# A change to a kernel

A Trainium2 kernel in Tile for eight cores. Each change is traced through the code before it is run; then its result is given, and at the end why.

## The reference

~~~python
import jax, jax.numpy as jnp
from jax import lax
import numpy as np
D_MODEL = 2048
BATCH = 1
SEQ = 512
DEPTH = 1
D_RWKV = D_MODEL // 2
D_POOL = D_MODEL - D_RWKV
HEAD_SIZE = 64
N_HEADS = D_RWKV // HEAD_SIZE
DECAY_LORA = 64
ICLR_LORA = 64
VRES_LORA = 32
POOL_WINDOWS = (2, 4, 8, 16)
N_POOL_GROUPS = len(POOL_WINDOWS)
POOL_GROUP_DIM = D_POOL // N_POOL_GROUPS
D_PLE = 256
N_SHIFT = 3 * D_RWKV + DECAY_LORA + ICLR_LORA
N_IN = N_SHIFT + D_RWKV + 2 * D_POOL
RMS_EPS = 1e-6
GN_EPS = 64e-5
KK_EPS = 1e-12
kernel_name = "hybrid_rwkv7_multiscale_pool_trunk"
def rms_norm(x, g):
    xf = x.astype(jnp.float32)
    y = xf * lax.rsqrt(jnp.mean(xf * xf, axis=-1, keepdims=True) + RMS_EPS)
    return (y * g.astype(jnp.float32)).astype(x.dtype)
def token_shift(s):
    return jnp.pad(s, ((0, 0), (1, 0), (0, 0)))[:, :-1]
def wkv7_scan(r, w, k, v, kk, a):
    B, T, H, N = r.shape
    def step(S, inp):
        r_t, w_t, k_t, v_t, kk_t, a_t = inp
        sa = jnp.einsum('bhvk,bhk->bhv', S, -kk_t)
        S = (S * w_t[:, :, None, :]
             + sa[..., None] * (kk_t * a_t)[:, :, None, :]
             + v_t[..., None] * k_t[:, :, None, :])
        y_t = jnp.einsum('bhvk,bhk->bhv', S, r_t)
        return S, y_t
    xs = tuple(jnp.moveaxis(t, 1, 0) for t in (r, w, k, v, kk, a))
    S0 = jnp.zeros((B, H, N, N), jnp.float32)
    _, ys = lax.scan(step, S0, xs)
    return jnp.moveaxis(ys, 0, 1)
def head_group_norm(y, w, b):
    B, T, H, N = y.shape
    mean = jnp.mean(y, axis=-1, keepdims=True)
    var = jnp.mean(jnp.square(y - mean), axis=-1, keepdims=True)
    yn = (y - mean) * lax.rsqrt(var + GN_EPS)
    return yn.reshape(B, T, H * N) * w.astype(jnp.float32) + b.astype(jnp.float32)
def causal_multiscale_pool(u):
    B, T, _ = u.shape
    ug = u.astype(jnp.float32).reshape(B, T, N_POOL_GROUPS, POOL_GROUP_DIM)
    c = jnp.cumsum(ug, axis=1)
    pos = jnp.arange(1, T + 1, dtype=jnp.float32)
    means = []
    for g, win in enumerate(POOL_WINDOWS):
        cg = c[:, :, g]
        prev = jnp.pad(cg, ((0, 0), (win, 0), (0, 0)))[:, :T]
        cnt = jnp.minimum(pos, jnp.float32(win))
        means.append((cg - prev) / cnt[None, :, None])
    mean = jnp.stack(means, axis=2)
    return mean - ug
def setup_float32(seed: int = 0) -> dict:
    key = jax.random.key(0)
    ks = jax.random.split(key, 24)
    f32 = jnp.float32
    nrm = lambda k, s, sc: jax.random.normal(k, s, f32) * sc
    L = DEPTH
    return {
        "x": nrm(ks[0], (BATCH, SEQ, D_MODEL), 1.0),
        "p": nrm(ks[1], (DEPTH, BATCH, SEQ, D_PLE), 1.0),
        "norm_g": 1.0 + nrm(ks[2], (L, D_MODEL), 0.02),
        "w_in": nrm(ks[3], (L, D_MODEL, N_IN), D_MODEL ** -0.5),
        "mu": jax.random.uniform(ks[4], (L, N_SHIFT), f32),
        "w0": jax.random.uniform(ks[5], (L, D_RWKV), f32, minval=-6.0, maxval=1.0),
        "w_up": nrm(ks[6], (L, DECAY_LORA, D_RWKV), 0.1 * DECAY_LORA ** -0.5),
        "a0": nrm(ks[7], (L, D_RWKV), 0.1),
        "a_up": nrm(ks[8], (L, ICLR_LORA, D_RWKV), 0.1 * ICLR_LORA ** -0.5),
        "v0": nrm(ks[9], (L - 1, D_RWKV), 0.1),
        "v_down": nrm(ks[10], (L - 1, D_RWKV, VRES_LORA), D_RWKV ** -0.5),
        "v_up": nrm(ks[11], (L - 1, VRES_LORA, D_RWKV), 0.5 * VRES_LORA ** -0.5),
        "k_k": 0.85 + nrm(ks[12], (L, D_RWKV), 0.02),
        "k_a": 1.0 + nrm(ks[13], (L, D_RWKV), 0.02),
        "r_k": nrm(ks[14], (L, N_HEADS, HEAD_SIZE), 0.1),
        "ln_w": 1.0 + nrm(ks[15], (L, D_RWKV), 0.02),
        "ln_b": nrm(ks[16], (L, D_RWKV), 0.01),
        "w_pool": nrm(ks[17], (L, N_POOL_GROUPS, POOL_GROUP_DIM, POOL_GROUP_DIM), POOL_GROUP_DIM ** -0.5),
        "pool_scale": 0.5 + nrm(ks[18], (L, D_POOL), 0.05),
        "w_out": nrm(ks[19], (L, D_MODEL, D_MODEL), D_MODEL ** -0.5),
        "w_ple": nrm(ks[20], (L, D_PLE, D_MODEL), D_PLE ** -0.5),
        "w_pg": nrm(ks[21], (L, D_MODEL, D_MODEL), D_MODEL ** -0.5),
        "b_pg": nrm(ks[22], (L, D_MODEL), 0.01),
        "final_g": 1.0 + nrm(ks[23], (D_MODEL,), 0.02),
    }
def reference_float32(x, p, norm_g, w_in, mu, w0, w_up, a0, a_up, v0, v_down, v_up, k_k, k_a, r_k,
              ln_w, ln_b, w_pool, pool_scale, w_out, w_ple, w_pg, b_pg, final_g):
    B, T, _ = x.shape
    dt = x.dtype
    f32 = jnp.float32
    v_first = None
    o1 = D_RWKV
    o2 = 2 * D_RWKV
    o3 = 3 * D_RWKV
    o4 = o3 + DECAY_LORA
    for i in range(DEPTH):
        h = rms_norm(x, norm_g[i])
        z = jnp.einsum('btd,dn->btn', h, w_in[i])
        zs = z[..., :N_SHIFT]
        g_rwkv = z[..., N_SHIFT:N_SHIFT + D_RWKV]
        u = z[..., N_SHIFT + D_RWKV:N_SHIFT + D_RWKV + D_POOL]
        g_pool = z[..., N_SHIFT + D_RWKV + D_POOL:]
        zs = zs + (token_shift(zs) - zs) * mu[i]
        r = zs[..., :o1]
        k = zs[..., o1:o2]
        v = zs[..., o2:o3]
        wd = zs[..., o3:o4]
        ad = zs[..., o4:]
        w_loglog = -jax.nn.softplus(-(w0[i] + jnp.tanh(wd) @ w_up[i])) - 0.5
        decay = jnp.exp(-jnp.exp(w_loglog.astype(f32)))
        a = jax.nn.sigmoid(a0[i] + ad @ a_up[i])
        if i == 0:
            v_first = v
        else:
            nu = jax.nn.sigmoid(v0[i - 1] + (v @ v_down[i - 1]) @ v_up[i - 1])
            v = v + (v_first - v) * nu
        kk = (k * k_k[i]).astype(f32).reshape(B, T, N_HEADS, HEAD_SIZE)
        kk = kk / jnp.maximum(jnp.linalg.norm(kk, axis=-1, keepdims=True), KK_EPS)
        k = k * (1.0 + (a - 1.0) * k_a[i])
        rh = r.astype(f32).reshape(B, T, N_HEADS, HEAD_SIZE)
        kh = k.astype(f32).reshape(B, T, N_HEADS, HEAD_SIZE)
        vh = v.astype(f32).reshape(B, T, N_HEADS, HEAD_SIZE)
        ah = a.astype(f32).reshape(B, T, N_HEADS, HEAD_SIZE)
        wh = decay.reshape(B, T, N_HEADS, HEAD_SIZE)
        y = wkv7_scan(rh, wh, kh, vh, kk, ah)
        y = head_group_norm(y, ln_w[i], ln_b[i])
        bonus = jnp.sum(rh * kh * r_k[i].astype(f32), axis=-1, keepdims=True) * vh
        y_rwkv = (y + bonus.reshape(B, T, D_RWKV)).astype(dt) * jax.nn.silu(g_rwkv)
        d = causal_multiscale_pool(u).astype(dt)
        y_pool = jnp.einsum('btgc,gcd->btgd', d, w_pool[i]).reshape(B, T, D_POOL)
        y_pool = y_pool * pool_scale[i] * jax.nn.silu(g_pool)
        y_mix = jnp.concatenate([y_rwkv, y_pool], axis=-1)
        x = x + jnp.einsum('btc,cd->btd', y_mix, w_out[i])
        gate = jax.nn.sigmoid(jnp.einsum('btd,de->bte', x, w_pg[i]) + b_pg[i])
        x = x + gate * jnp.einsum('btq,qd->btd', p[i], w_ple[i])
    return rms_norm(x, final_g)
_drawn_inputs = setup_float32
def setup_float32(seed=0):
    import zlib
    import numpy as np
    out = dict(_drawn_inputs(seed))
    spreads = {}
    factors = {'norm_g': 3.573,
     'w_up': 52.104,
     'a0': 3.607,
     'a_up': 3.809,
     'k_k': 200.0,
     'k_a': 7.509,
     'ln_w': 64.0,
     'ln_b': 200.0,
     'pool_scale': 21.985,
     'b_pg': 200.0,
     'final_g': 23.773,
     'p': 8.0,
     'w_ple': 8.0,
     'w_pg': 8.0}
    for name, (base, spread) in spreads.items():
        noise = np.random.default_rng([zlib.crc32(name.encode()), seed]).standard_normal(out[name].shape)
        drawn = base * np.exp(spread * noise) if base else spread * noise
        out[name] = __import__('jax').numpy.asarray(drawn.astype(out[name].dtype))
    for name, factor in factors.items():
        out[name] = (out[name] * factor).astype(out[name].dtype)
    return out
def setup_inputs():
    return {k: jnp.asarray(v).astype(jnp.bfloat16) for k, v in setup_float32(0).items()}
def reference(**inputs):
    out = reference_float32(**{k: v.astype(jnp.float32) for k, v in inputs.items()})
    return jax.tree.map(lambda v: v.astype(jnp.bfloat16), out)
~~~

## The kernel

This version passes the check below. Parts that the changes do not touch are left out, as marked.

~~~python
import math
import ml_dtypes
import numpy as np
import concourse.bass as bass
from concourse import mybir
BF = mybir.dt.bfloat16
F32 = mybir.dt.float32
ACT = mybir.ActivationFunctionType
ALU = mybir.AluOpType
C8 = ("core_a", "core_b", "hbm")
SYNC = mybir.DependencyInfo(mybir.DependencyClass.Sync, mybir.DependencyReason.DATA)
def input_shard_spec():
# ... lines 13 to 33 left out
def _consts():
    i = np.arange(128)
    row, col = i[:, None], i[None, :]
# ... lines 37 to 44 left out
    for s in LEVELS:
        m = (row // (2 * s) == col // (2 * s)) & ((row // s) % 2 == 1) & ((col // s) % 2 == 0)
        parts["h%d" % s] = (m | (row == col)).astype(np.float32)
    parts["ones64"] = same.astype(np.float32) / 64.0
    for w in range(4):
        k = np.arange(128)[:, None]
        parts["sel%d" % w] = ((k < 16) & (k % 8 == 2 * w + col // 64)).astype(np.float32)
    parts["center"] = parts["ident"] - same.astype(np.float32) / 64.0
# ... lines 53 to 70 left out
def kernel(tc, ins, outs):
    nc = tc.nc
    V, S, G, P, Y = nc.vector, nc.scalar, nc.gpsimd, nc.tensor, nc.sync
    off, cst_np = _consts()
    ncst = cst_np.shape[1]
    cst_d = nc.inline_tensor(cst_np)
    band_d = nc.inline_tensor(_bands())
    out = outs[0]
    w_in = ins["w_in"][0].rearrange("(a p) n -> p a n", p=128)
    CS = 0.5 * math.exp(-0.5)
    with tc.sbuf_pool(name="sb", bufs=1) as sb, tc.sbuf_pool(name="wk", bufs=2) as wk, tc.psum_pool(
        name="ps", bufs=1
    ) as ps:
        def T(shape, dt, name):
            return sb.tile(shape, dt, name=name)
        def zt(name):
            return ps.tile([128, 512], F32, name=name, tag="z", bufs=2)
        def trt(name):
            return ps.tile([128, 1024], BF, name=name, tag="z", bufs=2)
# ... lines 90 to 96 stand in the diff
        yd = T([128, 18 * 512], BF, "yd")
        ygp = yd[:, 0:4096].rearrange("p (r t) -> p r t", r=8)
        dg = yd[:, 4096:].rearrange("p (r t) -> p r t", r=10)
        fing = yd[:, 0:8256].rearrange("p (w r f) -> p w r f", w=4, r=8)
        xg = hg[:].rearrange("p a t -> p (a t)").rearrange("p (w r a t) -> p w r a t", w=4, r=8, a=2)
# ... lines 102 to 108 stand in the diff
            def bcast(dst, src, **kw):
                sem = next(sem_iter)
                inc = cc.remote_dma_broadcast_einops(dst, src, remote_sem=sem, **kw)
                cc.wait_inc(sem, inc, acquire=[dst])
            order = tc.manual_schedule(engines={getattr(mybir.EngineType, e) for e in ("SP", "Pool", "PE")})
            order.__enter__()
# ... lines 115 to 124 stand in the diff
            def C(name, w=128):
                return cst[:, off[name] : off[name] + w]
            def wload(name, col, n=128, dep=None):
                w = sb.tile([128, 16, n], BF, name=name, tag="w", bufs=5)
                d = Y.dma_start(out=w[:], in_=w_in[:, :, bass.ds(col, n)])
                if dep is not None:
                    tc.add_manual_dep(d.ins, dep.ins.name, SYNC, reason="after h is ready")
                return w
            w_l = sb.tile([128, 16, 128], BF, name="w_l", tag="w", bufs=5)
            Y.dma_start(out=w_l[:], in_=w_in[:, :, 3072:3200])
            pid = Y.partition_id()
            pgrp = P.partition_id() >> 1
            prow = T([128, 128], BF, "prow")
            V.memset(prow[:], 0.0)
            Y.dma_start(
                out=prow[0:3, :], in_=ins["mu"][0, 0:3072].rearrange("(a n) -> a n", a=3)[:, bass.ds(pid * 128, 128)]
            )
            w_k = wload("w_k", pid * 128 + 1024)
            names = ["mu_r", "mu_k", "mu_v", "mu_l", "w0", "a0", "k_k", "k_a", "r_k", "ln_w", "ln_b", "pool_scale"]
            pi = {n: i for i, n in enumerate(names)}
            S.dma_start(out=prow[3:4, :], in_=ins["mu"][0:1, 3072:3200])
            for n in names[4:]:
                src = ins[n].rearrange("a b c -> a (b c)") if n == "r_k" else ins[n]
                (G if pi[n] < 9 else S).dma_start(out=prow[pi[n] : pi[n] + 1, :], in_=src[0:1, :])
# ... lines 149 to 160 stand in the diff
            gpp = bank[4][:].bitcast(BF)
# ... lines 162 to 188 stand in the diff
            wup = T([128, 128], BF, "wup")
            aup = T([128, 128], BF, "aup")
            V.memset(wup[64:128, :], 0.0)
            V.memset(aup[0:64, :], 0.0)
            S.dma_start(out=wup[0:64, :], in_=ins["w_up"][0])
            S.dma_start(out=aup[64:128, :], in_=ins["a_up"][0])
# ... lines 195 to 218 stand in the diff
            for kk in range(16):
                if kk == 15:
# ... lines 221 to 229 stand in the diff
            w_r = wload("w_r", pid * 128, 128, last)
            w_v = wload("w_v", pid * 128 + 2048, 128, last)
            Y.dma_start(out=cst[:, 384:], in_=cst_d[:, 384:])
# ... lines 233 to 235 left out
            def late(eng, dst, src):
                d = eng.dma_start(out=dst, in_=src)
                tc.add_manual_dep(d.ins, last.ins.name, SYNC, reason="after h is ready")
            band = T([128, 3, 128], BF, "band")
            late(Y, band[:].rearrange("p a b -> p (a b)"), band_d[bass.ds((pid >> 1) * 128, 128), :])
            wpl = T([128, 2, 128], BF, "wpl")
            late(Y, wpl[:], ins["w_pool"][0, 0].rearrange("(a p) n -> p a n", p=128))
            wo = T([128, 16, 256], BF, "wo")
            late(Y, wo[:], ins["w_out"][0].rearrange("(a p) n -> p a n", p=128))
            wple = T([128, 2, 256], BF, "wple")
            late(Y, wple[:], ins["w_ple"][0].rearrange("(a p) n -> p a n", p=128))
            bpg = T([128, 256], BF, "bpg")
            G.memset(bpg[:], 0.0)
            late(Y, bpg[0:1, :], ins["b_pg"][0:1, :])
            fgb = T([128, 256], BF, "fgb")
            late(Y, fgb[:], ins["final_g"][:].unsqueeze(0).broadcast_to([128, 256]))
            wpg = T([128, 16, 256], BF, "wpg")
            late(Y, wpg[:], ins["w_pg"][0].rearrange("(a p) n -> p a n", p=128))
            xT = T([128, 8, 2, 64], BF, "xT")
            S.copy(out=xT[:].rearrange("p (a j) b t -> p j b a t", a=2)[:, :, 0].rearrange("p j a t -> p j a t"),
                   in_=xp.rearrange("p (j b a t) -> p j b a t", j=4, b=2, a=2)[:, :, 0])
            S.copy(out=xT[:].rearrange("p (a j) b t -> p j b a t", a=2)[:, :, 1],
                   in_=xp.rearrange("p (j b a t) -> p j b a t", j=4, b=2, a=2)[:, :, 1])
            lnb = T([128, 1], F32, "lnb")
            G.memset(lnb[:], 8.0 * math.log(2.0))
            lblo = T([128, 1], BF, "lblo")
            G.memset(lblo[:], 0.0)
            smask = T([128, 8, 64], BF, "smask")
            G.memset(smask[:], 1.0)
            G.memset(smask[:, :, 0:1], 0.0)
            eP = T([128, 8, 65], F32, "eP")
            G.memset(eP[:, :, 0:1], 1.0)
            ar = T([128, 4, 2, 2, 128], BF, "ar")
            G.memset(ar[:], 0.0)
            b_tc = T([128, 4, 2, 128], BF, "b_tc")
            k_tc = T([128, 4, 2, 128], BF, "k_tc")
            G.memset(b_tc[:], 0.0)
            G.memset(k_tc[:], 0.0)
            wz = T([128, 4, 4, 64], BF, "wz")
            G.memset(wz[:], 0.0)
            Qp = T([128, 4, 3, 64], BF, "Qp")
            G.memset(Qp[:], 0.0)
            ST = T([128, 8, 128], BF, "ST")
            G.memset(ST[:, 0], 0.0)
            def zmm(acc, w, low=False, hooks={}):
                for kk in range(16):
                    if kk in hooks:
                        hooks[kk]()
                    if low and kk == 15:
                        for k0 in range(16):
                            P.matmul(
                                acc[:, 0:1], lhsT=w[:, KT[k0], :], rhs=hlg[:, 0, k0 : k0 + 1], start=False, stop=False
# ... lines 288 to 310 stand in the diff
            rkb = T([128, 128], BF, "rkb")
            def col(n):
                return pc[:, pi[n] : pi[n] + 1]
            def params():
                pp = bank[4][:].bitcast(BF)
                P.transpose(pp[:, 0:128], prow[:], C("ident"))
                V.tensor_copy(out=pc[:, 0:12], in_=pp[:, 0:12])
                V.tensor_scalar(out=pd[:, 0:4], in0=pc[:, 0:4], scalar1=-1.0, scalar2=1.0, op0=ALU.mult, op1=ALU.add)
                V.tensor_scalar(out=pd[:, 4:6], in0=pc[:, 4:6], scalar1=0.5, scalar2=None, op0=ALU.mult)
                V.tensor_scalar(out=pd[:, 6:7], in0=col("k_a"), scalar1=0.5, scalar2=None, op0=ALU.mult)
                V.tensor_scalar(out=pd[:, 7:8], in0=col("k_a"), scalar1=-0.5, scalar2=1.0, op0=ALU.mult, op1=ALU.add)
                V.tensor_scalar(out=pd[:, 8:9], in0=col("pool_scale"), scalar1=0.5, scalar2=None, op0=ALU.mult)
# ... lines 323 to 340 stand in the diff
                out=lt1[:, 1:512], in0=lzf[:, 0:511], scalar=pc[:, 3:4], in1=lt0[:, 1:512], op0=ALU.mult, op1=ALU.add
            )
            lb = T([128, 512], BF, "lb")
# ... lines 344 to 351 stand in the diff
            pw = bank[1]
            P.matmul(pw[:], lhsT=wup[:], rhs=lb[:], start=True, stop=True)
            pa = bank[2]
            P.matmul(pa[:], lhsT=aup[:], rhs=lb[:], start=True, stop=True)
            V.tensor_tensor(out=lblo[64:128, :], in0=lt1[64:128, 0:1], in1=lb[64:128, 0:1], op=ALU.subtract)
            pa0 = bank[3]
            P.matmul(pa0[:, 0:1], lhsT=aup[:], rhs=lb[:, 0:1], start=True, stop=False)
            P.matmul(pa0[:, 0:1], lhsT=aup[:], rhs=lblo[:], start=False, stop=True)
            sqk = T([128, 512], BF, "sqk")
            S.activation(out=sqk[:], in_=k_s[:], func=ACT.Square, scale=col("k_k"))
            ssk = bank[0]
            for w in range(4):
                P.matmul(
                    ssk[:, 2 * w : 2 * w + 2], lhsT=sqk[:, w * 128 : (w + 1) * 128], rhs=C("ones")[:, 0::64],
                    start=True, stop=True,
# ... lines 367 to 373 stand in the diff
            tha = T([128, 512], BF, "tha")
            S.activation(out=tha[:], in_=pa[:], func=ACT.Tanh, scale=0.5, bias=pd[:, 5:6])
            V.tensor_scalar(out=th[:], in0=th[:], scalar1=1.0, scalar2=None, op0=ALU.add)
            sc = wk.tile([128, 512], F32, name="sc", tag="th")
            V.tensor_tensor_scan(
                out=sc[:], data0=smask[:].rearrange("p c t -> p (c t)"), data1=th[:], initial=0.0,
                op0=ALU.mult, op1=ALU.add,
            )
            ff = T([128, 512], BF, "ff")
            S.activation(out=ff[:], in_=tha[:], func=ACT.Identity, scale=pd[:, 6:7], bias=pd[:, 7:8])
            km = T([128, 512], BF, "km")
            G.tensor_tensor(out=km[:], in0=k_s[:], in1=ff[:], op=ALU.mult)
            rhl = T([128, 16], BF, "rhl")
            rhT = T([16, 128], BF, "rhT")
            rn = bank[0]
            def norms():
                V.tensor_copy(out=rhl[:, 0:8], in_=rnt[:])
                V.tensor_tensor(out=rhl[:, 8:16], in0=rnt[:], in1=rhl[:, 0:8], op=ALU.subtract)
                rhp = bank[5][:].bitcast(BF)
                P.transpose(rhp[0:16, 0:128], rhl[:], C("ident"))
                V.tensor_copy(out=rhT[:], in_=rhp[0:16, 0:128])
            def spread():
                for w in range(4):
                    P.matmul(
# ... lines 398 to 404 stand in the diff
            eN = T([128, 512], F32, "eN")
            S.activation(out=eN[:], in_=sc[:], func=ACT.Exp, scale=CS)
            S.activation(out=eP[:, :, 1:65], in_=sc3, func=ACT.Exp, scale=-CS)
            kt_ = T([128, 512], BF, "kt_")
            G.tensor_tensor(out=kt_[:], in0=km[:], in1=eN[:], op=ALU.mult)
            aa = T([128, 512], BF, "aa")
            V.tensor_scalar(out=aa[:], in0=tha[:], scalar1=0.5, scalar2=0.5, op0=ALU.mult, op1=ALU.add)
            kkn = T([128, 512], BF, "kkn")
            V.scalar_tensor_tensor(out=kkn[:], in0=k_s[:], scalar=col("k_k"), in1=rn[:], op0=ALU.mult, op1=ALU.mult)
            b1 = T([128, 512], BF, "b1")
            V.tensor_tensor(out=b1[:], in0=kkn[:], in1=aa[:], op=ALU.mult)
            bt = T([128, 512], BF, "bt")
            V.tensor_tensor(out=bt[:], in0=b1[:], in1=eN[:], op=ALU.mult)
            al = T([128, 8, 64], BF, "al")
# ... lines 419 to 435 stand in the diff
            rkm = T([128, 512], BF, "rkm")
            G.tensor_tensor(out=rkm[:], in0=r_s[:], in1=km[:], op=ALU.mult)
            early.__exit__(None, None, None)
            pT = T([128, 2, 64], BF, "pT")
            ptp = bank[4][:].bitcast(BF)
            P.transpose(ptp[:, 0:128], ph[:], C("ident"))
            S.copy(out=pT[:].rearrange("p a t -> p (a t)"), in_=ptp[:, 0:128])
# ... lines 443 to 450 stand in the diff
            wp = T([128, 4, 2, 64], BF, "wp")
            alf = al[:].rearrange("p c t -> p (c t)")
            tp4, tp5 = bank[4][:].bitcast(BF), bank[5][:].bitcast(BF)
            for src, tp in ((alf, tp4[:, 0:512]), (bt, tp4[:, 512:1024]), (kt_, tp5[:, 0:512])):
                for w in range(4):
                    P.transpose(tp[:, w * 128 : (w + 1) * 128], src[:, w * 128 : (w + 1) * 128], C("ident"))
            S.copy(out=al_tb[:, :, :, 0, :], in_=tp4[:, 0:512].rearrange("p (w h f) -> p w h f", w=4, h=2))
            def pairm(n):
                return C(n).unsqueeze(1).broadcast_to([128, 2, 128])
            def two(t):
                return t.rearrange("p (h t) -> p h t", h=2)
            def hx(h, o=0):
                return slice(o + h * 128, o + (h + 1) * 128)
# ... lines 464 to 471 left out
            def gram(w, a):
                ws = slice(w * 128, (w + 1) * 128)
                g_ = bank[w] if a == 0 else zt("g_")
                for i, src in enumerate((bt, kt_)):
                    for h in range(2):
                        P.matmul(g_[:, hx(h, 256 * i)], lhsT=src[:, ws], rhs=ar[:, w, h, a], start=True, stop=True)
# ... lines 478 to 482 left out
                if a == 0:
                    V.tensor_tensor(out=R1[:, w], in0=R1[:, w], in1=pairm("ident"), op=ALU.add)
# ... lines 485 to 487 left out
            def first(w):
                xt_, av = bank[w][:, 0:128].bitcast(BF), bank[w][:, 256:384]
                for h in range(2):
                    P.transpose(xt_[:, hx(h)], Z[:, w, h], C("ident"))
# ... lines 492 to 521 left out
            def ops_m(w):
                for c in range(2):
                    o_ = bank[w][:, hx(c, 256)]
# ... lines 525 to 553 left out
            def y_norm(w):
# ... lines 555 to 558 left out
                for h in range(2):
                    o_ = yps[:, h * 64 : h * 64 + 64]
                    P.matmul(o_, lhsT=qb[:, w, h], rhs=ut[:, w, h], start=False, stop=False)
                    P.matmul(o_, lhsT=qk[:, w, h], rhs=vt[:, w, h], start=False, stop=False)
# ... lines 563 to 566 left out
                sqy = wk.tile([128, 128], BF, name="sqy", tag="sqy")
                ssy = wk.tile([128, 2], F32, name="ssy", tag="ssy")
                for h in range(2):
                    hs = slice(h * 64, h * 64 + 64)
                    S.activation(
                        out=sqy[:, hs], in_=yps[:, hs], func=ACT.Square, scale=0.125, accum_out=ssy[:, h : h + 1]
                    )
                V.tensor_scalar(out=ssy[:], in0=ssy[:], scalar1=64e-5, scalar2=None, op0=ALU.add)
                G.tensor_tensor(out=ssy[:], in0=ssy[:], in1=mhalf8[:, 0:2], op=ALU.pow)
                yn = wk.tile([128, 128], BF, name="yn", tag="yn")
                V.tensor_tensor(
                    out=yn[:].rearrange("p (h v) -> p h v", h=2), in0=yps.rearrange("p (h v) -> p h v", h=2),
                    in1=ssy[:].unsqueeze(2).broadcast_to([128, 2, 64]), op=ALU.mult,
# ... lines 580 to 582 left out
            def y_send(w):
                ws = slice(w * 128, (w + 1) * 128)
                ytp = bank[w][:, 256:512].bitcast(BF)
                P.transpose(ytp[:, 0:128], yns[w][:], C("ident"))
                rg = wk.tile([128, 128], F32, name="rg", tag="rg")
                V.scalar_tensor_tensor(
                    out=rg[:], in0=ytp[:, 0:128], scalar=col("ln_w"), in1=bv[:, ws], op0=ALU.mult, op1=ALU.add
# ... lines 590 to 593 left out
                bcast(ygr[:, w], yrm[:, ws], repeat="R p t -> S p R t")
            sg2 = []
            def fillers():
                utm = T([128, 4, 128], BF, "utm")
                zu = zt("zu")
                for w in range(4):
                    for kk in range(16):
                        P.matmul(
                            zu[:, w * 128 : (w + 1) * 128], lhsT=hg[:, kk, w * 128 : (w + 1) * 128],
                            rhs=w_u[:, KT[kk], :], start=(kk == 0), stop=(kk == 15),
# ... lines 604 to 613 stand in the diff
                    yield
                    if kk == 5:
                        dT = T([128, 512], BF, "dT")
                        dp = zt("dp")
                        for w in range(4):
                            o_ = dp[:, w * 128 : (w + 1) * 128]
                            P.matmul(o_, lhsT=utm[:, w, :], rhs=band[:, min(w, 1), :], start=True, stop=(w == 0))
                            if w:
                                P.matmul(o_, lhsT=utm[:, w - 1, :], rhs=band[:, 2, :], start=False, stop=True)
                        S.copy(out=dT[:], in_=dp[:])
                        bcast(dg[:, 0:8, :], dT[:], repeat="R p t -> S p R t")
                        yield
                sp2 = gate(zgp, "sp2")
                zg = zt("zg")
# ... lines 628 to 646 stand in the diff
                        w = 2 * w2 + q
                        for a in range(2):
                            P.matmul(
                                pps[:, q * 256 : (q + 1) * 256], lhsT=pTg[:, a, w * 128 : (w + 1) * 128],
                                rhs=wple[:, a, :], start=(a == 0), stop=(a == 1),
                            )
                        yield
                    S.mul(out=ple[:, 2 * w2 : 2 * w2 + 2, :].rearrange("p a b -> p (a b)"), in_=pps[:], mul=0.5)
                for ct in range(2):
                    acc = zt("oacc")
                    for k in range(8):
                        P.matmul(
                            acc[:], lhsT=wo[:, 8 + k, ct * 128 : ct * 128 + 128], rhs=ygp[:, k, :],
                            start=(k == 0), stop=(k == 7),
                        )
                        yield
                    V.tensor_tensor(out=xpool[:, ct, :], in0=acc[:], in1=xo[:, ct, :], op=ALU.add)
# ... lines 664 to 666 left out
            def fill(n):
                for _ in range(n):
# ... lines 669 to 671 left out
            def out_rwkv(w):
                acc = bank[w][:, 0:256]
                for ct in range(2):
                    for k in range(8):
                        P.matmul(
                            acc[:, ct * 128 : ct * 128 + 128], lhsT=wo[:, k, ct * 128 : ct * 128 + 128],
                            rhs=ygr[:, w, k, :], start=(k == 0), stop=(k == 7),
                        )
                V.tensor_tensor(
                    out=xn[:, w], in0=acc[:, 0:256].rearrange("p (c t) -> p c t", c=2),
# ... lines 682 to 687 stand in the diff
                S.copy(out=xtm[:, w, :], in_=xtp[:, 0:256])
            fof = T([128, 4, 129], F32, "fof")
            fo = fof[:].rearrange("p w f -> p (w f)").bitcast(BF).rearrange("p (w f) -> p w f", w=4)
            ssf = yd[:, 0:8256].bitcast(F32).rearrange("p (w r f) -> p w r f", w=4, r=8)
            def gate_ple(w):
                acc = bank[w][:, 256:512]
                a_ = acc[:, 0:256]
                P.matmul(a_, lhsT=C("row0"), rhs=bpg[:], start=True, stop=False)
                for kt in range(16):
                    P.matmul(a_, lhsT=xg[:, w, kt // 2, kt % 2, :], rhs=wpg[:, kt, :], start=False, stop=(kt == 15))
                gt = wk.tile([128, 256], F32, name="gt", tag="gt")
                S.activation(out=gt[:], in_=a_, func=ACT.Tanh, scale=0.5)
                V.scalar_tensor_tensor(
                    out=gt[:], in0=gt[:], scalar=1.0, in1=ple[:, w, :], op0=ALU.add, op1=ALU.mult
                )
                V.tensor_tensor(out=gt[:], in0=gt[:], in1=xtm[:, w, :], op=ALU.add)
                jk = wk.tile([128, 256], BF, name="jk", tag="jk")
                S.activation(out=jk[:], in_=gt[:], func=ACT.Square, accum_out=fof[:, w, 128:129])
                V.tensor_tensor(out=fo[:, w, 0:256], in0=gt[:], in1=fgb[:], op=ALU.mult)
                bcast(ssf[:, w], fof[:, w], repeat="R p f -> S p R f")
            def finish(w):
                st = wk.tile([128, 1], F32, name="st", tag="st")
                V.tensor_reduce(out=st[:], in_=ssf[:, w, :, 128], axis=mybir.AxisListType.X, op=ALU.add)
                V.tensor_scalar(out=st[:], in0=st[:], scalar1=1.0 / 2048, scalar2=1e-6, op0=ALU.mult, op1=ALU.add)
                G.tensor_tensor(out=st[:], in0=st[:], in1=mhalf8[:, 0:1], op=ALU.pow)
                fw = fing[:, w, :, 0:256]
                V.tensor_scalar(out=fw, in0=fw, scalar1=st[:], scalar2=None, op0=ALU.mult)
                (Y if w % 2 == 0 else S).dma_start(
                    out=out[0, w * 128 : (w + 1) * 128, :].rearrange("t (r f) -> t r f", r=8), in_=fw
# ... lines 717 to 722 stand in the diff
                P.matmul(
                    vp[:, w * 128 : (w + 1) * 128], lhsT=v_s[:, w * 128 : (w + 1) * 128], rhs=C("center"),
                    start=True, stop=True,
                )
            S.copy(out=vt[:], in_=vp[:].rearrange("p (w h f) -> p w h f", w=4, h=2))
# ... lines 728 to 730 left out
            for dst, tp in ((b_tc, tp4[:, 512:1024]), (k_tc, tp5[:, 0:512])):
                for c in range(2):
                    cs = slice(c * 64, c * 64 + 64)
                    S.copy(out=dst[cs, :, c, :], in_=tp[cs].rearrange("p (w f) -> p w f", w=4))
            bon = zt("bon")
# ... lines 736 to 742 stand in the diff
            V.tensor_copy(out=d0[0:1, :], in_=rk0[0:1, 0:2])
            fill(3)
            for i, s in enumerate(LEVELS):
# ... lines 746 to 774 left out
                    y_send(c // 2 - 2)
            y_send(2)
            fill(4)
# ... lines 778 to 793 stand in the diff
~~~

## The check

Each version is built for the chip and then run in the instruction-level simulator with its race detector on. The run must end, and the outputs must be finite and agree with the reference within bounds. A version can fail by a data race, a semaphore race, a deadlock, NaN or inf, wrong values, a read of memory that it has not written, or a refusal by the build. The simulator fills memory that was never written with NaN and refuses most reads of bytes that still belong to an earlier tile. Tile gives a tile its slot at its first write; tiles of one tag take their slots in the order in which the code first writes them, while other ready work may be reordered; a deadlock over slots is found when the kernel is built.

## Change 1, to the kernel above

~~~diff
--- before.py
+++ after.py
@@ -90,7 +90,6 @@
         bank = [ps.tile([128, 512], F32, name="bank%d" % w) for w in range(6)]
         hg = T([128, 16, 512], BF, "hg")
         lzg = T([128, 8, 64], F32, "lzg")
-        rsg = T([128, 8, 64], F32, "rsg")
         pTg = T([128, 2, 512], BF, "pTg")
         xo = T([128, 2, 512], BF, "xo")
         ygr = T([128, 4, 8, 128], BF, "ygr")
@@ -102,7 +101,7 @@
         hlg = T([128, 8, 16], BF, "hlg")
         with tc.collective(
             replica_groups=[list(range(8))],
-            shared_outs=[t[:] for t in (hg, lzg, rsg, pTg, xo, ygr, yd, hlg)],
+            shared_outs=[t[:] for t in (hg, lzg, pTg, xo, ygr, yd, hlg)],
             sems=24,
         ) as cc:
             sem_iter = iter(cc.sems)
@@ -115,10 +114,10 @@
             early = tc.manual_schedule(engines={getattr(mybir.EngineType, e) for e in ("DVE", "Activation")})
             early.__enter__()
             xh = T([128, 1024], BF, "xh")
-            for a in range(2):
-                Y.dma_start(out=xh[a * 64 : (a + 1) * 64, :], in_=ins["x"][0, :, a * 1024 : (a + 1) * 1024])
+            Y.dma_start(out=xh[0:64, :], in_=ins["x"][0, :, 0:1024])
+            S.dma_start(out=xh[64:128, :], in_=ins["x"][0, :, 1024:2048])
             cst = T([128, ncst], BF, "cst")
-            S.dma_start(out=cst[:, :384], in_=cst_d[:, :384])
+            Y.dma_start(out=cst[:, :384], in_=cst_d[:, :384])
             gbr = T([128, 128], BF, "gbr")
             V.memset(gbr[:], 0.0)
             S.dma_start(out=gbr[0:16, :], in_=ins["norm_g"][0].rearrange("(k p) -> k p", p=128))
@@ -149,12 +148,8 @@
             mhalf8 = T([128, 8], F32, "mhalf8")
             mhalf = mhalf8[:, 0:4]
             G.memset(mhalf8[:], -0.5)
-            onesf = T([128, 128], F32, "onesf")
-            G.memset(onesf[:], 1.0)
             pairf = T([128, 128], F32, "pairf")
             V.tensor_copy(out=pairf[:], in_=C("pair"))
-            e0f = T([128, 1], F32, "e0f")
-            V.tensor_copy(out=e0f[:], in_=C("ident", 1))
             hsel = T([128, 2], F32, "hsel")
             V.tensor_copy(out=hsel[:], in_=C("ones")[:, 0::64])
             KT = [(kk // 2) + 8 * (kk % 2) for kk in range(16)]
@@ -162,27 +157,6 @@
             P.transpose(gpp[:, 0:128], gbr[:], C("ident"))
             g0 = T([128, 16], F32, "g0")
             V.tensor_copy(out=g0[:].rearrange("p (j a) -> p a j", a=2), in_=gpp[:, 0:16].rearrange("p (a j) -> p a j", a=2))
-            hT = T([128, 16, 64], BF, "hT")
-            xp = bank[0][:].bitcast(BF)
-            for j in range(8):
-                P.transpose(xp[:, j * 128 : (j + 1) * 128], xh[:, j * 128 : (j + 1) * 128], C("ident"))
-            xp3 = xp.rearrange("p (k t) -> p k t", t=64)
-            for i in range(4):
-                ks = slice(4 * i, 4 * i + 4)
-                V.tensor_tensor(
-                    out=hT[:, ks, :], in0=xp3[:, ks, :], in1=g0[:, ks].unsqueeze(2).broadcast_to([128, 4, 64]),
-                    op=ALU.mult,
-                )
-                if i % 2:
-                    ks = slice(4 * i - 4, 4 * i + 4)
-                    bcast(
-                        hg[:, ks, :].rearrange("p k (r t) -> p k r t", r=8), hT[:, ks, :], repeat="R p k t -> S p k R t"
-                    )
-            def warm(n):
-                for _ in range(n):
-                    P.matmul(
-                        bank[3][:], lhsT=C("ident"), rhs=hT[:, 0:8, :].rearrange("p k t -> p (k t)"), start=True, stop=True
-                    )
             sqj = wk.tile([128, 1024], BF, name="sqj", tag="th")
             ssx = T([128, 2], F32, "ssx")
             S.activation(out=sqj[:], in_=xh[:], func=ACT.Square, accum_out=ssx[:, 0:1])
@@ -195,24 +169,46 @@
             ph = T([128, 128], BF, "ph")
             for a in range(2):
                 S.dma_start(out=ph[a * 64 : (a + 1) * 64, :], in_=ins["p"][0, 0, :, a * 128 : (a + 1) * 128])
-            warm(2)
+            def warm(n):
+                for _ in range(n):
+                    P.matmul(bank[3][:, 0:384], lhsT=C("ident"), rhs=cst[:, 0:384], start=True, stop=True)
+            warm(5)
             sst = bank[4]
             P.matmul(sst[:, 0:1], lhsT=pairf[:], rhs=ssx[:, 0:1], start=True, stop=True)
+            warm(5)
             rs = T([128, 1], F32, "rs")
             V.tensor_scalar(out=rs[:], in0=sst[:, 0:1], scalar1=1.0 / 2048, scalar2=1e-6, op0=ALU.mult, op1=ALU.add)
             G.tensor_tensor(out=rs[:], in0=rs[:], in1=mhalf8[:, 0:1], op=ALU.pow)
-            rsd = T([128, 64], F32, "rsd")
-            V.tensor_scalar(out=rsd[:], in0=C("ident", 64), scalar1=rs[:], scalar2=None, op0=ALU.mult)
-            warm(4)
-            rsp = bank[4]
-            P.matmul(rsp[:, 0:64], lhsT=onesf[:], rhs=rsd[:], start=True, stop=True)
-            rso = T([128, 64], F32, "rso")
-            V.tensor_copy(out=rso[:], in_=rsp[:, 0:64])
-            bcast(rsg[:], rso[:], repeat="R p t -> S p R t")
-            rsf = rsg[:].rearrange("p r t -> p (r t)")
+            rdh = T([128, 128], BF, "rdh")
+            rdl = T([128, 128], BF, "rdl")
+            V.tensor_scalar(out=rdh[:], in0=C("ident"), scalar1=rs[:], scalar2=None, op0=ALU.mult)
+            V.scalar_tensor_tensor(
+                out=rdl[:], in0=C("ident"), scalar=rs[:], in1=rdh[:], op0=ALU.mult, op1=ALU.subtract
+            )
+            hT = T([128, 16, 64], BF, "hT")
             h0 = T([128, 16], F32, "h0")
+            for i in range(4):
+                hp = bank[i // 2][:, (i % 2) * 256 : (i % 2) * 256 + 256]
+                for j in range(2):
+                    xb, o_ = xh[:, (2 * i + j) * 128 : (2 * i + j + 1) * 128], hp[:, j * 128 : (j + 1) * 128]
+                    P.matmul(o_, lhsT=xb, rhs=rdh[:], start=True, stop=False)
+                    P.matmul(o_, lhsT=xb, rhs=rdl[:], start=False, stop=True)
+                ks = slice(4 * i, 4 * i + 4)
+                V.tensor_tensor(
+                    out=hT[:, ks, :], in0=hp.rearrange("p (k t) -> p k t", k=4),
+                    in1=g0[:, ks].unsqueeze(2).broadcast_to([128, 4, 64]), op=ALU.mult,
+                )
+                if i % 2:
+                    ks = slice(4 * i - 4, 4 * i + 4)
+                    bcast(
+                        hg[:, ks, :].rearrange("p k (r t) -> p k r t", r=8), hT[:, ks, :], repeat="R p k t -> S p k R t"
+                    )
             h0lo = T([128, 16], BF, "h0lo")
-            V.tensor_tensor(out=h0[:], in0=xp3[:, :, 0], in1=g0[:], op=ALU.mult)
+            for b in range(2):
+                ks = slice(8 * b, 8 * b + 8)
+                V.tensor_tensor(
+                    out=h0[:, ks], in0=bank[b][:].rearrange("p (k t) -> p k t", k=8)[:, :, 0], in1=g0[:, ks], op=ALU.mult
+                )
             V.tensor_tensor(out=h0lo[:], in0=h0[:], in1=hT[:, :, 0], op=ALU.subtract)
             bcast(hlg[:], h0lo[:], repeat="R p k -> S p R k")
             lz = bank[5]
@@ -221,9 +217,12 @@
                     for k0 in range(16):
                         P.matmul(lz[:, 0:1], lhsT=w_l[:, KT[k0], :], rhs=h0lo[:, k0 : k0 + 1], start=False, stop=False)
                 P.matmul(lz[:, 0:64], lhsT=w_l[:, KT[kk], :], rhs=hT[:, kk, :], start=(kk == 0), stop=(kk == 15))
+            xp = bank[2][:].bitcast(BF)
+            for j in range(8):
+                P.transpose(xp[:, j * 128 : (j + 1) * 128], xh[:, j * 128 : (j + 1) * 128], C("ident"))
             warm(5)
             lzs = T([128, 64], F32, "lzs")
-            V.tensor_tensor(out=lzs[:], in0=lz[:, 0:64], in1=rso[:], op=ALU.mult)
+            V.tensor_copy(out=lzs[:], in_=lz[:, 0:64])
             bcast(lzg[:], lzs[:], repeat="R p t -> S p R t")
             sent = T([128, 1], F32, "sent")
             last = G.memset(sent[:], 0.0)
@@ -288,23 +287,20 @@
                             )
                     P.matmul(acc[:], lhsT=w[:, KT[kk], :], rhs=hg[:, kk, :], start=(kk == 0), stop=(kk == 15))
             def shift(acc, mi, name):
-                zz = wk.tile([128, 513], F32, name="zz_" + name, tag="zz")
                 t1 = wk.tile([128, 512], F32, name="t1_" + name, tag="t1")
                 o = T([128, 512], BF, name)
-                V.memset(zz[:, 0:1], 0.0)
-                V.tensor_tensor(out=zz[:, 1:513], in0=acc, in1=rsf, op=ALU.mult)
-                S.activation(out=t1[:], in_=zz[:, 1:513], func=ACT.Copy, scale=pd[:, mi : mi + 1])
+                S.activation(out=t1[:], in_=acc, func=ACT.Copy, scale=pd[:, mi : mi + 1])
+                V.tensor_copy(out=o[:, 0:1], in_=t1[:, 0:1])
                 V.scalar_tensor_tensor(
-                    out=o[:], in0=zz[:, 0:512], scalar=pc[:, mi : mi + 1], in1=t1[:], op0=ALU.mult, op1=ALU.add
+                    out=o[:, 1:512], in0=acc[:, 0:511], scalar=pc[:, mi : mi + 1], in1=t1[:, 1:512],
+                    op0=ALU.mult, op1=ALU.add,
                 )
                 return o, t1
             def gate(acc, name):
-                zz = wk.tile([128, 513], F32, name="zz_" + name, tag="zz")
-                V.tensor_tensor(out=zz[:, 0:512], in0=acc[:], in1=rsf, op=ALU.mult)
                 th_ = wk.tile([128, 512], F32, name="th_" + name, tag="th")
-                S.activation(out=th_[:], in_=zz[:, 0:512], func=ACT.Tanh, scale=0.5)
+                S.activation(out=th_[:], in_=acc[:], func=ACT.Tanh, scale=0.5)
                 o = T([128, 512], F32, name)
-                V.scalar_tensor_tensor(out=o[:], in0=th_[:], scalar=1.0, in1=zz[:, 0:512], op0=ALU.add, op1=ALU.mult)
+                V.scalar_tensor_tensor(out=o[:], in0=th_[:], scalar=1.0, in1=acc[:], op0=ALU.add, op1=ALU.mult)
                 return o
             pc = T([128, 16], F32, "pc")
             pd = T([128, 16], F32, "pd")
@@ -323,18 +319,12 @@
                 V.tensor_scalar(out=rkb[:], in0=C("ones"), scalar1=col("r_k"), scalar2=None, op0=ALU.mult)
             zk = zt("zk")
             zmm(zk, w_k, True, {8: params})
-            rcp = bank[4][:, 256:260]
-            for w in range(4):
-                P.matmul(rcp[:, w : w + 1], lhsT=rsf[:, w * 128 : (w + 1) * 128], rhs=e0f[:], start=True, stop=True)
-            rsc = T([128, 4], F32, "rsc")
+            warm(5)
             lzf = lzg[:].rearrange("p r t -> p (r t)")
             lt0 = wk.tile([128, 512], F32, name="lt0", tag="th")
             S.activation(out=lt0[:], in_=lzf, func=ACT.Copy, scale=pd[:, 3:4])
-            zz = wk.tile([128, 513], F32, name="zz_k", tag="zz")
-            V.memset(zz[:, 0:1], 0.0)
-            V.tensor_tensor(out=zz[:, 1:513], in0=zk[:], in1=rsf, op=ALU.mult)
             t1 = wk.tile([128, 512], F32, name="t1_k", tag="t1")
-            S.activation(out=t1[:], in_=zz[:, 1:513], func=ACT.Copy, scale=pd[:, 1:2])
+            S.activation(out=t1[:], in_=zk[:], func=ACT.Copy, scale=pd[:, 1:2])
             lt1 = wk.tile([128, 512], F32, name="lt1", tag="th")
             V.tensor_copy(out=lt1[:, 0:1], in_=lt0[:, 0:1])
             V.scalar_tensor_tensor(
@@ -344,8 +334,9 @@
             S.activation(out=lb[0:64, :], in_=lt1[0:64, :], func=ACT.Tanh)
             V.tensor_copy(out=lb[64:128, :], in_=lt1[64:128, :])
             k_s = T([128, 512], BF, "k_s")
+            V.tensor_copy(out=k_s[:, 0:1], in_=t1[:, 0:1])
             V.scalar_tensor_tensor(
-                out=k_s[:], in0=zz[:, 0:512], scalar=pc[:, 1:2], in1=t1[:], op0=ALU.mult, op1=ALU.add
+                out=k_s[:, 1:512], in0=zk[:, 0:511], scalar=pc[:, 1:2], in1=t1[:, 1:512], op0=ALU.mult, op1=ALU.add
             )
             k0f = T([128, 1], F32, "k0f")
             V.tensor_copy(out=k0f[:], in_=t1[:, 0:1])
@@ -367,7 +358,7 @@
                 )
             rnt = T([128, 8], F32, "rnt")
             V.tensor_scalar(out=rnt[:], in0=ssk[:, 0:8], scalar1=1e-24, scalar2=None, op0=ALU.max)
-            V.tensor_copy(out=rsc[:], in_=rcp)
+            warm(5)
             G.tensor_tensor(out=rnt[:], in0=rnt[:], in1=mhalf8[:], op=ALU.pow)
             th = wk.tile([128, 512], F32, name="th", tag="th")
             S.activation(out=th[:], in_=pw[:], func=ACT.Tanh, scale=0.5, bias=pd[:, 4:5])
@@ -398,7 +389,7 @@
                         rn[:, w * 128 : (w + 1) * 128], lhsT=C("sel%d" % w)[0:16, :], rhs=rhT[:], start=True, stop=True
                     )
             zr = zt("zr")
-            zmm(zr, w_r, True, {6: norms, 12: spread})
+            zmm(zr, w_r, True, {4: norms, 8: spread})
             f0 = T([128, 1], F32, "f0")
             S.activation(out=f0[:], in_=pa0[:, 0:1], func=ACT.Tanh, scale=0.5, bias=pd[:, 5:6])
             sc3 = sc[:].rearrange("p (c t) -> p c t", c=8)
@@ -419,17 +410,15 @@
             V.tensor_tensor(
                 out=al[:], in0=kkn[:].rearrange("p (c t) -> p c t", c=8), in1=eP[:, :, 0:64], op=ALU.mult
             )
-            for h in range(2):
-                hs = slice(h * 64, h * 64 + 64)
-                V.tensor_copy(out=ar[hs, :, h, 0, :], in_=al[hs].rearrange("p (w c) t -> p w (c t)", w=4))
+            V.tensor_copy(out=ar[0:64, :, 0, 0, :], in_=al[0:64].rearrange("p (w c) t -> p w (c t)", w=4))
+            S.copy(out=ar[64:128, :, 1, 0, :], in_=al[64:128].rearrange("p (w c) t -> p w (c t)", w=4))
             r_s, t1 = shift(zr[:], 0, "r_s")
             rt = T([128, 8, 64], BF, "rt")
             V.tensor_tensor(
                 out=rt[:], in0=r_s[:].rearrange("p (c t) -> p c t", c=8), in1=eP[:, :, 1:65], op=ALU.mult
             )
-            for h in range(2):
-                hs = slice(h * 64, h * 64 + 64)
-                V.tensor_copy(out=ar[hs, :, h, 1, :], in_=rt[hs].rearrange("p (w c) t -> p w (c t)", w=4))
+            V.tensor_copy(out=ar[0:64, :, 0, 1, :], in_=rt[0:64].rearrange("p (w c) t -> p w (c t)", w=4))
+            S.copy(out=ar[64:128, :, 1, 1, :], in_=rt[64:128].rearrange("p (w c) t -> p w (c t)", w=4))
             V.tensor_scalar(out=f0[:], in0=f0[:], scalar1=pd[:, 6:7], scalar2=pd[:, 7:8], op0=ALU.mult, op1=ALU.add)
             V.tensor_scalar(out=f0[:], in0=f0[:], scalar1=k0f[:], scalar2=None, op0=ALU.mult)
             V.tensor_tensor(out=f0[:], in0=t1[:, 0:1], in1=f0[:], op=ALU.mult)
@@ -443,8 +432,8 @@
             bcast(xo[:].rearrange("p a (r t) -> p a r t", r=8), xT[:], rearrange="R p S a t -> S p a R t")
             bcast(pTg[:].rearrange("p a (r t) -> p a r t", r=8), pT[:], repeat="R p a t -> S p a R t")
             zv = zt("zv")
-            zmm(zv, w_v)
-            v_s, t1 = shift(zv[:], 2, "v_s")
+            for kk in range(10):
+                P.matmul(zv[:], lhsT=w_v[:, KT[kk], :], rhs=hg[:, kk, :], start=(kk == 0), stop=False)
             al_tb = T([128, 4, 2, 2, 64], BF, "al_tb")
             vt = T([128, 4, 2, 64], BF, "vt")
             ut = T([128, 4, 2, 64], BF, "ut")
@@ -604,10 +593,7 @@
                         )
                         if kk % 4 == 3:
                             yield
-                for w in range(4):
-                    S.activation(
-                        out=utm[:, w, :], in_=zu[:, w * 128 : (w + 1) * 128], func=ACT.Copy, scale=rsc[:, w : w + 1]
-                    )
+                S.copy(out=utm[:].rearrange("p a b -> p (a b)"), in_=zu[:])
                 zgp = zt("zgp")
                 for kk in range(16):
                     P.matmul(zgp[:], lhsT=w_gp[:, KT[kk], :], rhs=hg[:, kk, :], start=(kk == 0), stop=(kk == 15))
@@ -628,19 +614,20 @@
                 for kk in range(16):
                     P.matmul(zg[:], lhsT=w_g[:, KT[kk], :], rhs=hg[:, kk, :], start=(kk == 0), stop=(kk == 15))
                     yield
+                    if kk == 8:
+                        yp = zt("yp")
+                        for ct in range(2):
+                            P.matmul(
+                                yp[:], lhsT=wpl[:, ct, :], rhs=dg[:, bass.ds(pgrp * 2 + ct, 1), :].rearrange("p a t -> p (a t)"),
+                                start=(ct == 0), stop=(ct == 1),
+                            )
+                        yield
+                        ypm = T([128, 512], BF, "ypm")
+                        V.scalar_tensor_tensor(
+                            out=ypm[:], in0=yp[:], scalar=pd[:, 8:9], in1=sp2[:], op0=ALU.mult, op1=ALU.mult
+                        )
+                        bcast(ygp, ypm[:], repeat="R p t -> S p R t")
                 sg2.append(gate(zg, "sg2"))
-                yp = zt("yp")
-                for ct in range(2):
-                    P.matmul(
-                        yp[:], lhsT=wpl[:, ct, :], rhs=dg[:, bass.ds(pgrp * 2 + ct, 1), :].rearrange("p a t -> p (a t)"),
-                        start=(ct == 0), stop=(ct == 1),
-                    )
-                yield
-                ypm = T([128, 512], BF, "ypm")
-                V.scalar_tensor_tensor(
-                    out=ypm[:], in0=yp[:], scalar=pd[:, 8:9], in1=sp2[:], op0=ALU.mult, op1=ALU.mult
-                )
-                bcast(ygp, ypm[:], repeat="R p t -> S p R t")
                 for w2 in range(2):
                     pps = zt("pps")
                     for q in range(2):
@@ -682,6 +669,7 @@
                     in1=xpool[:, :, w * 128 : (w + 1) * 128], op=ALU.add,
                 )
                 bcast(xg[:, w], xn[:, w], repeat="R p a t -> S p R a t")
+            def own(w):
                 xtp = trt("xtp")
                 for ct in range(2):
                     P.transpose(xtp[:, ct * 128 : (ct + 1) * 128], xn[:, w, ct, :], C("ident"))
@@ -717,6 +705,9 @@
                 )
             for w in range(4):
                 gram(w, 0)
+            for kk in range(10, 16):
+                P.matmul(zv[:], lhsT=w_v[:, KT[kk], :], rhs=hg[:, kk, :], start=False, stop=(kk == 15))
+            v_s, t1 = shift(zv[:], 2, "v_s")
             fill(8)
             vp = zt("vp")
             for w in range(4):
@@ -736,7 +727,7 @@
             P.matmul(bon[:], lhsT=rkb[:], rhs=rkm[:], start=True, stop=True)
             bv = T([128, 512], F32, "bv")
             V.tensor_tensor(out=bv[:], in0=bon[:], in1=v_s[:], op=ALU.mult)
-            V.tensor_scalar(out=bv[:], in0=bv[:], scalar1=col("ln_b"), scalar2=None, op0=ALU.add)
+            G.tensor_scalar(out=bv[:], in0=bv[:], scalar1=col("ln_b"), scalar2=None, op0=ALU.add)
             rk0 = bank[4]
             P.matmul(rk0[0:1, 0:2], lhsT=f0[:], rhs=hsel[:], start=True, stop=True)
             d0 = T([128, 2], F32, "d0")
@@ -778,16 +769,16 @@
             y_send(3)
             for _ in work:
                 pass
-            out_rwkv(0)
-            out_rwkv(1)
-            out_rwkv(2)
+            for w in range(4):
+                out_rwkv(w)
+            for w in range(4):
+                own(w)
             gate_ple(0)
-            out_rwkv(3)
             gate_ple(1)
+            gate_ple(2)
             finish(0)
-            gate_ple(2)
+            gate_ple(3)
             finish(1)
-            gate_ple(3)
             finish(2)
             finish(3)
             order.__exit__(None, None, None)
~~~

### Trace

1. Hunks in order.
 - `rsg` leaves the tiles and `shared_outs`, so one broadcast and one semaphore use go.
 - The `xh` and `cst[:, :384]` loads swap between the SP and Activation queues.
 - `onesf` and `e0f` go.
 - The old `hT` block (transposes in bank 0, old `warm`) goes.
 - A new `warm` writes `bank[3][:, 0:384]`; `rdh`/`rdl` are diagonals of `rs`; `hT` comes from matmuls in banks 0 and 1; `h0` is read per bank.
 - `xp` moves to bank 2; `lzs` becomes a plain copy.
 - `shift`, `gate` and the k path read PSUM directly, without `zz` or `rsf`.
 - `rcp`/`rsc` go; `warm(5)` is added after `zmm(zk...)` and again after `rnt`.
 - The hooks of `zr` move to 4 and 8; half of the `ar` copies go to ScalarE.
 - `zv` is split 10 + 6 around `gram(w, 0)`.
 - `utm` is copied unscaled; `yp`/`ypm` and the `ygp` broadcast move into the `zg` loop at `kk == 8`.
 - `own(w)` is split off `out_rwkv`; `bv` add goes to Pool; the tail is reordered.

2. Semaphores. Printed `bcast` calls are now hg 2, hlg 1, lzg 1, xo 1, pTg 1, dg 1, ygp 1, ygr 4, xg 4, ssf 4, which is 20 of `sems=24`. Before it was 21, so the iterator never runs out, and each broadcast still has its own semaphore.

3. New `hT`. `xh` has partition a*64+t and 1024 columns. For i=0, j=0, `xb` is [128, 128] and `rdh` is diag(rs), so `o_` holds feature by (a, t), scaled by rs. Columns run a then t, giving k = 2j+a, which matches `KT = kk//2 + 8*(kk%2)`. For i=3 the bank is 1, columns 256:512, ks 12:16. The two matmuls of each group are adjacent (`start=True`, then `stop=True`), so a later `start=True` in the same bank clears bits of finished groups only; the Trainium skill's PSUM page says that bits are cleared and data kept. `rdl` adds the bf16 remainder of rs. Does rs exist on all 128 partitions? `sst` is [128, 1] from `pairf` [128, 128]; the definition of "pair" is left out, but its 128 columns produce all 128 rows.

4. `h0`. `bank[b]` viewed as k=8, t=64 at t=0 gives [128, 8], with k = 8b..8b+7. Both banks are filled by then, and `h0lo` follows. Scaling by rs is now inside h, so dropping `rsf` in `shift` and `gate`, `rso` in `lzs` and `rsc` in `utm` is consistent. No printed line still uses `rsf`, `rso`, `rsc`, `onesf`, `e0f` or `xp3`.

5. Operand legality. `shift` reads `acc[:, 0:511]` from PSUM with `t1` in SBUF, one PSUM input. `gate` has `th_` in SBUF and `acc` in PSUM. `bv` on Pool reads SBUF `bv` and a `pc` column. All are allowed. Column 0 of `o` and `k_s` is written by its own `tensor_copy`, and columns 1:512 by the fused op, so no byte is unwritten.

6. Bank 2. `xp` holds 8 x 128 bf16, which is 2048 bytes, one bank. The `xT` copies read it on ScalarE. `pa` writes bank 2 later on PE; Tile holds that write until the copies have read. No cycle: the copies need only the transposes.

7. Bank 3 and `warm`. The function is `P.matmul(bank[3][:, 0:384], lhsT=C("ident"), rhs=cst[:, 0:384], start=True, stop=True)`. Its constants are loaded before use, and 384 fp32 fit the bank. The calls before `lb` have no other user of bank 3 in the printed lines. The last call needs its neighbours. In PE program order (PE is under `manual_schedule` until the end):
 - `pa0 = bank[3]`, then two matmuls into `pa0[:, 0:1]`, from `aup` with `lb` and `lblo`;
 - the four `ssk` matmuls in bank 0;
 - the new `warm(5)` after `rnt`;
 - the `zr` matmuls.
 The reader is `S.activation(out=f0[:], in_=pa0[:, 0:1], func=ACT.Tanh, scale=0.5, bias=pd[:, 5:6])`, printed after `zmm(zr, w_r, ...)`. Is there an earlier read of `pa0`? None is printed, and the old code had no PE write of bank 3 between the two.

8. Following that. `warm` has `start=True`, so column 0 is overwritten, with ident.T @ cst[:, 0], which is column 0 of the constants. `f0` is traced after `warm`, so Tile gives it a dependency on the last writer; it reads finite constants in an ordered way. There is no race and no NaN. `f0` becomes tanh(0.5·cst[p,0] + 0.5·a0) in place of tanh(0.5·(a_up·ad + a0)). The token-0 a-gate loses its LoRA term.

9. Does that reach the output? `f0` is multiplied by `pd[:, 6:7]` (k_a/2) and offset, then by `k0f` and by r at token 0 (`t1[:, 0:1]`), summed per head with `hsel` into `rk0`, and copied to `d0[0:1, :]`. The consumer of `d0` is left out; its content is r0·k0 per head at token 0, the factor by which v0 becomes y at the first token. With k_a near 7.5, the factor 1+(a-1)k_a swings through zero as a moves over 0..1. The lost term sums 64 products, a_up entries near 0.05 against inputs of a few units, so it is of order one. Head sums can therefore change sign. Group norm removes size but not sign, and ln_w is near 64, so a flipped head is a large error in token 0, spread by `w_out` over all 2048 features. The care given to this path (`hlg`, `lblo`, `k0f`, `f0`) indicates that token 0 is within reach of the bounds.

10. `zv` split. `zv` holds one "z" slot through `gram(w, 0)`, which uses `bank[w]`; the finishing six matmuls have `start=False` on a bank no other printed line touches. `shift` comes before `vp` and `bon`. This closes.

11. `yp` inside `zg`. Does the earlier `ygp` send let a peer write `xg`, which aliases `hg`, while kk 9..15 of `zg` still read `hg`? A peer's `out_rwkv(w)` also needs this core's `ygr[:, w]`. The lines that would use `sg2` in `y_send` are left out, though the reference multiplies y_rwkv by silu(g_rwkv), which `sg2` holds, so the `ygr` send should follow all `zg` matmuls. Slots: `zg` one, `yp` the other, after `dp` is copied out; `ypm` frees it without needing `zg`. One yield more precedes `sg2.append`; the fill counts are partly left out.

12. Tail. `ssf[:, w]` overlays `ygp` and `dg`; a peer sends it only after receiving `xg[:, w]` from every core, which depends on `xpool`, hence on all `ygp` reads. `own` writes `xtm` before `gate_ple` reads it. Ordered.

13. Weighing. The fault certain on every schedule is the second `warm(5)` overwriting `pa0[:, 0:1]` in bank 3 before `f0` reads it. The left-out `sg2` and fill lines carry only possible faults. The result is forecast to be finite and ordered, but wrong at the first token.

Verdict before the run: it gives wrong values (chance of passing: 6 in 100).

### Result

The version gave wrong values.

~~~text
AssertionError: relative error 2.586334e-02 > 2e-2
assert 0.025863339534112288 < 0.02
~~~

## Trying a fix

Steps 7 and 8 found this fault; the relative error 2.586334e-02 over the bound 2e-2 fits it. The repair must keep `pa0` whole until `f0` reads it. Columns from 384 of bank 3 lie outside `warm`, so every warming matmul stays.

~~~diff
--- before.py
+++ after.py
@@ -346,5 +346,5 @@
             P.matmul(pa[:], lhsT=aup[:], rhs=lb[:], start=True, stop=True)
             V.tensor_tensor(out=lblo[64:128, :], in0=lt1[64:128, 0:1], in1=lb[64:128, 0:1], op=ALU.subtract)
-            pa0 = bank[3]
+            pa0 = bank[3][:, 384:512]
             P.matmul(pa0[:, 0:1], lhsT=aup[:], rhs=lb[:, 0:1], start=True, stop=False)
             P.matmul(pa0[:, 0:1], lhsT=aup[:], rhs=lblo[:], start=False, stop=True)
~~~

`warm` writes columns 0:384 and `pa0` now uses column 384. The later `start=True` clears only written-bits of a finished group, so the data survives until `f0`. No space is added, and the order of engines on bank 3 is unchanged. The remaining risk is a second fault hidden by this one: the measured error is only modestly above the bound, so precision elsewhere could share in it, and the early `ygp` send rests partly on left-out lines. Chance of passing: 87 in 100.

The patched version passed the check.

The patched version passed, so keeping column 384 of bank 3 for `pa0` is enough in the simulator; it was not run on a chip. The patch cures the fault and gives up neither a warming matmul nor an overlap of the change. The doubts in the forecast, a second hidden fault and the early `ygp` send that rests partly on left-out lines, did not come true in this run. Narrowing what `warm` writes would be another place to mend.

## Why change 1 failed

The deciding rule is that a `start=True` matmul overwrites the columns it names and clears only written-bits elsewhere in the bank, as the Trainium skill's PSUM page says. `pa0` in column 0 was therefore lost, while at column 384 its data stays. Before the change no printed `warm` came after the `pa0` matmuls. That the error lies at token 0 is likely, since the use of `d0` is left out. A chip would compute the same wrong value (not run): the overwrite follows program order.

The trace in hindsight. Steps 7 and 8 decided it, and they hold. Step 1 is wrong in one detail: it says that the `xh` and `cst[:, :384]` loads swap queues, but of the `xh` loads only that of `xh[64:128, :]` moves to the Activation queue, while `xh[0:64, :]` stays on SP. This has no part in the fault. The recount gives 20 broadcasts against 21 before, and `a_up` entries near 0.1/8·3.809 = 0.048. Step 9 rested on the left-out use of `d0` and an estimate that the error passes the bound; the message confirms only a relative error above 2e-2. Step 11 relied on left-out `y_send` lines, and step 3 on the unseen "pair" constant. The patched version keeps the `zg`, `zv`, `hT` and tail changes, so those doubts caused no failure in the simulator; it settles nothing about the chip.

To carry over. When dummy matmuls that keep TensorE busy are added at a new place, list every value in the columns they overwrite and check that its last reader is issued before them. With `start=True` such a matmul also clears the written-bits of its whole bank in the quadrants that it writes, so it must not fall inside an accumulation group still open there, whichever columns that group uses. Tile then orders a late read after the dummy write and raises no error.
